# A change to a kernel

A Trainium2 kernel in raw Bass. Each change is traced through the code before it is run; then its result is given, and at the end why.

## The inputs

From the reference program:

~~~python
D_MODEL = 1024
BATCH = 1
SEQ = 2048
DEPTH = 1
CTX_LEN = 256
GRID_W = 64
CONV_WIDTH = 512
HGRN_WIDTH = 512
MIX_WIDTH = CONV_WIDTH + HGRN_WIDTH
HGRN_HEAD_DIM = 128
HGRN_HEADS = HGRN_WIDTH // HGRN_HEAD_DIM
CONV_K = 31
CONV_PAD = (CONV_K - 1) // 2
CHUNK = 64
N_EXPERTS = 16
EXPERT_FF = D_MODEL
CAPACITY_FACTOR = 2
N_MOD = 6
EPS = 1e-6
OFF_CONV_A = 0
OFF_CONV_B = OFF_CONV_A + CONV_WIDTH
OFF_Q = OFF_CONV_B + CONV_WIDTH
OFF_I = OFF_Q + HGRN_WIDTH
OFF_FF = OFF_I + HGRN_WIDTH
OFF_FB = OFF_FF + HGRN_WIDTH
OFF_G = OFF_FB + HGRN_WIDTH
IN_COLS = OFF_G + HGRN_WIDTH
kernel_name = 'hymba_conformer_hgrn2_ecmoe_dit'
_drawn_inputs = setup_inputs
def setup_inputs(seed: int = 0) -> dict:
    key = jax.random.key(seed)
    ks = jax.random.split(key, 21)
    f32 = jnp.float32
    def nrm(k, shape, scale):
        return jax.random.normal(k, shape, f32) * scale
    return {
        'x': nrm(ks[0], (BATCH, SEQ, D_MODEL), 1.0),
        'c': nrm(ks[1], (BATCH, D_MODEL), 1.0),
        'ctx': nrm(ks[2], (BATCH, CTX_LEN, D_MODEL), 1.0),
        'c_ctx': nrm(ks[3], (D_MODEL,), 1.0),
        'ada_w': nrm(ks[4], (DEPTH, D_MODEL, N_MOD * D_MODEL), D_MODEL ** -0.5),
        'ada_b': nrm(ks[5], (DEPTH, N_MOD * D_MODEL), 0.02),
        'norm1_g': 1.0 + nrm(ks[6], (DEPTH, D_MODEL), 0.02),
        'w_in': nrm(ks[7], (DEPTH, D_MODEL, IN_COLS), D_MODEL ** -0.5),
        'conv_taps': nrm(ks[8], (DEPTH, CONV_K, CONV_WIDTH), CONV_K ** -0.5),
        'conv_bias': nrm(ks[9], (DEPTH, CONV_WIDTH), 0.02),
        'conv_ln_g': 1.0 + nrm(ks[10], (DEPTH, CONV_WIDTH), 0.02),
        'conv_ln_b': nrm(ks[11], (DEPTH, CONV_WIDTH), 0.02),
        'hgrn_lb_logits': nrm(ks[12], (DEPTH + 1, 2, HGRN_WIDTH), 0.5),
        'hgrn_norm_g': 1.0 + nrm(ks[13], (DEPTH, HGRN_WIDTH), 0.02),
        'w_out': nrm(ks[14], (DEPTH, MIX_WIDTH, D_MODEL), MIX_WIDTH ** -0.5),
        'norm2_g': 1.0 + nrm(ks[15], (DEPTH, D_MODEL), 0.02),
        'router_w': nrm(ks[16], (DEPTH, D_MODEL, N_EXPERTS), D_MODEL ** -0.5),
        'w_gate': nrm(ks[17], (DEPTH, N_EXPERTS, D_MODEL, EXPERT_FF), D_MODEL ** -0.5),
        'w_up': nrm(ks[18], (DEPTH, N_EXPERTS, D_MODEL, EXPERT_FF), D_MODEL ** -0.5),
        'w_down': nrm(ks[19], (DEPTH, N_EXPERTS, EXPERT_FF, D_MODEL), EXPERT_FF ** -0.5),
        'final_g': 1.0 + nrm(ks[20], (D_MODEL,), 0.02),
    }
def setup_inputs(seed=0):
    import zlib
    import numpy as np
    out = dict(_drawn_inputs(seed))
    spreads = {}
    factors = {'ctx': 6.908,
     'c_ctx': 5.569,
     'norm1_g': 2.703,
     'conv_bias': 16.882,
     'conv_ln_g': 34.736,
     'conv_ln_b': 38.463,
     'hgrn_norm_g': 13.742,
     'final_g': 8.747,
     'norm2_g': 8.0}
    for name, (base, spread) in spreads.items():
        noise = np.random.default_rng([zlib.crc32(name.encode()), seed]).standard_normal(out[name].shape)
        drawn = base * np.exp(spread * noise) if base else spread * noise
        out[name] = __import__('jax').numpy.asarray(drawn.astype(out[name].dtype))
    for name, factor in factors.items():
        out[name] = (out[name] * factor).astype(out[name].dtype)
    return out
~~~

## The kernel

This version passes the check below. Parts that the changes do not touch are left out, as marked.

~~~python
from contextlib import ExitStack
import concourse.bass as bass
from concourse import mybir
F32 = mybir.dt.float32
BF16 = mybir.dt.bfloat16
I32 = mybir.dt.int32
U32 = mybir.dt.uint32
ACT = mybir.ActivationFunctionType
ALU = mybir.AluOpType
AX = mybir.AxisListType
P = 128
D = 1024
KD = D // P
T = 2048
TC = 256
NT = T // P
SEG = 512
# ... lines 18 to 25 left out
CH = 32
NE = 16
CAP = 2 * T // NE
EPS = 1e-6
COL_A, COL_B, COL_Q, COL_I, COL_FF, COL_FB, COL_G = [512 * j for j in range(7)]
ROWW = D + NE
NOT_A_SLOT = 1000.0
class Mem:
    def __init__(self, nc, ctx, side=None):
        self.nc, self.ctx, self.side = nc, ctx, side
    def sb(self, name, shape, dt=F32):
        return self.ctx.enter_context(self.nc.sbuf_tensor(name, shape, dt, side=self.side))
    def ps(self, name, shape, dt=F32):
        return self.ctx.enter_context(self.nc.psum_tensor(name, shape, dt))
    def sem(self, name):
        return self.nc.alloc_semaphore(name)
    def sems(self, name, n):
        return [self.sem(f"{name}{i}") for i in range(n)]
def wait(engine, sem, value):
    if not (isinstance(value, int) and value <= 0):
        engine.wait_ge(sem, value)
# ... lines 47 to 57 left out
def modulate_stage(nc, K, I, scr, CW_):
    NCH = 4
# ... lines 60 to 62 left out
    with nc.cleanup_on_exit(), ExitStack() as ctx:
# ... lines 64 to 76 left out
        junk = m.sb("junk", [P, D], BF16)
# ... lines 78 to 84 left out
        c_in, col_in, adab_in, ada_in, x_in = (m.sem("c_in"), m.sem("col_in"), m.sem("adab_in"), m.sems("ada_in", NCH + 2),
                                               m.sems("x_in", len(groups)))
        c_th, c_sil, c_mix, row_out = m.sem("c_th"), m.sem("c_sil"), m.sem("c_mix"), m.sem("row_out")
        mod_ps, mod_sb, modc_ps, modc_sb = m.sem("mod_ps"), m.sem("mod_sb"), m.sem("modc_ps"), m.sem("modc_sb")
        a1_ok, ss_ok, std_ok, rstd_ok, xn_ok = m.sem("a1_ok"), m.sem("ss_ok"), m.sem("std_ok"), m.sem("rstd_ok"), m.sem("xn_ok")
        tp_ps, hf_ok, hi_ok, lod_ok, lop_ok = (m.sem("tp_ps"), m.sem("hf_ok"), m.sem("hi_ok"), m.sem("lod_ok"),
# ... lines 91 to 113 left out
        with nc.Block() as block:
# ... lines 115 to 153 left out
            def _(act):
# ... lines 155 to 160 left out
                def square(g, j):
# ... lines 162 to 168 left out
                    if j == n - 1:
                        act.wait_ge(ss_ok, t0 + n)
                        act.wait_ge(K["const_ok"], K["n_const"])
                        nc.scalar.activation(ss[:, g, 0:n], ss[:, g, 0:n], ACT.Sqrt, bias=K["eps"][:, 0:1],
                                             scale=1.0 / D).then_inc(std_ok, 1)
# ... lines 174 to 177 left out
                for g, (t0, n) in enumerate(groups):
                    s = 0 if g else 1
                    for k in range(KD):
# ... lines 181 to 184 left out
                        nc.scalar.activation(hf[:, q % 4, 0:n * P], pt[q % 4][:, 0:n * P], ACT.Identity,
                                             bias=modc[:, k, s:s + 1], scale=A1[:, k, s:s + 1]).then_inc(hf_ok, 1)
# ... lines 187 to 256 left out
            def _(pe):
# ... lines 258 to 260 left out
                for n in range(NCH):
                    nc.tensor.matmul(pm[n][0:CH], K["ones"][0:1, 0:CH], adab[0:1, n, :], start=True, stop=False,
                                     skip_group_check=True)
# ... lines 264 to 270 left out
                def columns(q):
# ... lines 272 to 313 left out
        self.st = m.sb("wst", [P, 4, KD, P])
        self.loaded, self.hi_ok, self.lo_ok = m.sems("cw_in", 4), m.sem("cw_hi"), m.sem("cw_lo")
# ... lines 316 to 327 left out
        self.st = st[:, 0:2]
        self.hi = st[:, 2].rearrange("p k n -> p (k n)").bitcast(BF16).rearrange("p (d k n) -> p d k n", d=2, k=KD)
        self.lo = st[:, 3].rearrange("p k n -> p (k n)").bitcast(BF16).rearrange("p (d k n) -> p d k n", d=2, k=KD)
        self.loaded, self.hi_ok, self.lo_ok = m.sems("hw_in", 2), m.sem("hw_hi"), m.sem("hw_lo")
# ... lines 332 to 340 left out
def conv_stage(nc, K, I, scr, CW_, GW_):
# ... lines 342 to 346 left out
    KIND = [("v", j) for j in range(JV)] + [(what, r) for what in "qg" for r in range(HEADS * NSEG)]
# ... lines 348 to 359 left out
    with nc.cleanup_on_exit(), ExitStack() as ctx:
# ... lines 361 to 391 left out
        sx_ok, ss_ok = m.sem("sx_ok"), m.sem("css_ok")
        mu_ps, xc_ok, sq_ok, va_ps, ln_ok, rs_ok = (m.sem("mu_ps"), m.sem("xc_ok"), m.sem("sq_ok"), m.sem("va_ps"),
# ... lines 394 to 417 left out
        with nc.Block() as block:
# ... lines 419 to 473 left out
            def _(act):
# ... lines 475 to 483 left out
                def job(j):
# ... lines 485 to 490 left out
                    rows = slice(0, 1) if KIND[j][0] == "mod" else slice(0, P)
# ... lines 492 to 520 left out
                for n in range(NSEG):
# ... lines 522 to 541 left out
                    for c in range(NCT):
# ... lines 543 to 547 left out
                        nc.scalar.activation(y[:, q % 2], sl, ACT.Identity, bias=lg[:, 1, c:c + 1],
                                             scale=lg[:, 0, c:c + 1]).then_inc(yh_ok, 1)
# ... lines 550 to 561 left out
            def _(dve):
# ... lines 563 to 568 left out
                def gated(c, n):
                    q = c * NSEG + n
                    dve.wait_ge(b_th, q + 1)
                    nc.vector.scalar_tensor_tensor(u[:, c % 2, n * SEG:(n + 1) * SEG], th[:, q % 2], 1.0, pa[q % 2][:],
                                                   ALU.add, ALU.mult).then_inc(u_ok, 1)
# ... lines 574 to 763 left out
def heads_stage(nc, K, I, scr, GW_):
# ... lines 765 to 772 left out
    READ = [2, 1, 3, 0]
# ... lines 774 to 791 left out
    def X(h, i):
# ... lines 793 to 808 left out
    with nc.cleanup_on_exit(), ExitStack() as ctx:
# ... lines 810 to 816 left out
        of = m.sb("of", [P, NSEG, SEG])
# ... lines 818 to 826 left out
        S = m.sb("S", [P, 2, 2, ST, P])
# ... lines 828 to 839 left out
        pout = K["pout"]
# ... lines 841 to 857 left out
        osq_ok, ms_ps, ln_ok, rs_ok = m.sem("osq_ok"), m.sem("ms_ps"), m.sem("hln_ok"), m.sem("hrs_ok")
# ... lines 859 to 890 left out
        with nc.Block() as block:
# ... lines 892 to 992 left out
            def _(act):
# ... lines 994 to 1036 left out
                def turn(h, i):
                    h, i = at(h, i)
                    p, n = i % 2, size(i)
                    wait(act, kt_ps, U(h, i) + 1)
                    wait(act, u_ps, U(h, i - 1))
                    nc.scalar.activation(KT[:, p, 0:n], pk[:, 0:n], ACT.Copy).then_inc(kt_ok, 1)
# ... lines 1043 to 1106 left out
                def last_inverse_root(j):
                    wait(act, ln_ok, LAST * NSEG + j + 1)
                    nc.scalar.activation(lrs[j], lrs[j], ACT.Exp, scale=-0.5).then_inc(rs_ok, 1)
# ... lines 1110 to 1121 left out
            def _(dve):
# ... lines 1123 to 1157 left out
                def decay_q(h, i):
# ... lines 1159 to 1162 left out
                    wait(dve, ee_ok, X(h, i) + 1)
# ... lines 1164 to 1166 left out
                def decay_q_start(h, i):
# ... lines 1168 to 1171 left out
                    wait(dve, qh_ok, X(h, i) + 1)
                    wait(dve, es_ok, U(h, i) + 1)
                    wait(dve, o_ps, X(h, i - 1))
# ... lines 1175 to 1177 left out
                def mask(h, i):
# ... lines 1179 to 1184 left out
                    wait(dve, at_ps, X(h, i) + 1)
                    wait(dve, o_ps, X(h, i - 1))
# ... lines 1187 to 1190 left out
                def chain(h, i):
                    p = i % 2
                    wait(dve, o_ps, X(h, i - 1))
                    wait(dve, u_ps, U(h, i) + 1)
                    wait(dve, es_ok, U(h, i) + 1)
                    for n, t in enumerate(order(i)):
                        d, b, k = state(i, n)
                        rows = pu[:, t * P:(t + 1) * P]
                        wait(dve, ch_ok, C(h, i) + n)
                        if UNITS[i][1] < 0 and n == 0:
                            nc.vector.tensor_copy(S[:, d, b, k, :], rows).then_inc(ch_ok, 1)
# ... lines 1202 to 1205 left out
                def collect(h, i):
# ... lines 1207 to 1211 left out
                    wait(dve, o_ps, X(h, i) + 1)
                    if first[i]:
                        nc.vector.tensor_copy(sl, po[i % 2][:]).then_inc(o_ok, 1)
                    else:
                        j = READ.index(s)
                        wait(dve, o_ok, X(h, i))
# ... lines 1218 to 1221 left out
                        nc.vector.tensor_tensor(of[:, j], sl, po[i % 2][:], ALU.add).then_inc(o_ok, 1)
# ... lines 1223 to 1259 left out
                def last_pre(j):
                    wait(dve, g_in, 16 * HEADS)
                    wait(dve, ng_ok, HEADS)
                    wait(dve, o_ok, X(LAST, 6 + j) + 1)
                    nc.vector.scalar_tensor_tensor(gT[:, seg(j)], of[:, j], ngh[:, 0:1], gT[:, seg(j)], ALU.mult, ALU.mult)\
                        .then_inc(lp_ok, 1)
                def last_scaled(j):
                    wait(dve, lp_ok, j + 1)
                    wait(dve, rs_ok, LAST * NSEG + j + 1)
                    nc.vector.tensor_tensor(of[:, j], gT[:, seg(j)], lrs[j], ALU.mult).then_inc(hm_ok, 1)
                def last_low(j):
                    wait(dve, hmh_ok, LAST * NSEG + j + 1)
                    nc.vector.tensor_tensor(lml[j], of[:, j], lmh[j], ALU.subtract).then_inc(hml_ok, 1)
                def last_split(w):
                    rows = out_rows(w)
# ... lines 1275 to 1294 left out
            def _(pe):
                def project(h, i, mm):
                    h, i = at(h, i)
                    d, n, t0 = UNITS[i][0], size(i), tok0(i)
                    k = mm // 3
                    if mm == 0:
                        wait(pe, w_lo, h * 2 + d + 1)
                        wait(pe, th_ok, U(h, i - 1))
                    w = (whi, whi, wlo)[mm % 3][:, d, k, :]
                    x = K[("hhi", "hlo", "hhi")[mm % 3]][:, k, t0:t0 + n]
                    ins = nc.tensor.matmul(pj[i % 2][:, 0:n], w, x, start=(mm == 0), stop=(mm == 3 * KD - 1))
                    if mm == 3 * KD - 1:
                        ins.then_inc(pj_ps, 1)
# ... lines 1308 to 1315 left out
                def score(h, i, n):
# ... lines 1317 to 1320 left out
                    if n == 0:
                        wait(pe, qh_ok, X(h, i) + 1)
                        wait(pe, kx_ok, X(h, i) * 3 + 3)
                        wait(pe, at_ok, X(h, i))
# ... lines 1325 to 1344 left out
                def output(h, i, mm):
# ... lines 1346 to 1349 left out
                    if mm == 0:
                        wait(pe, at_ok, X(h, i) + 1)
                        wait(pe, qi_ok, X(h, i) + 1)
                        wait(pe, o_ok, X(h, i - 1))
# ... lines 1354 to 1357 left out
                    else:
# ... lines 1359 to 1361 left out
                        ins = nc.tensor.matmul(po[p][:, t * P:(t + 1) * P], S[:, d, b, k, :], QI[:, p, t * P:(t + 1) * P],
                                               start=False, stop=(n == ST - 1), skip_group_check=True)
# ... lines 1364 to 1369 left out
                for i in range(1, 3):
                    for mm in range(3 * KD):
                        project(0, i, mm)
                transposes(0, 0)
                def one(h, prev, cur, nxt):
                    for i in range(NU):
                        ahead = there(i + 3, prev, cur, nxt)
                        for mm in range(ST):
                            if cur:
                                update(h, i, mm)
                            if ahead:
                                project(h, i + 3, mm)
                        for mm in range(2 * ST):
                            if there(i - 1, prev, cur, nxt):
                                output(h, i - 1, mm)
                            if ahead and mm < ST:
                                project(h, i + 3, ST + mm)
# ... lines 1387 to 1392 left out
                        for n in range(ST * BLK):
                            if ahead:
                                project(h, i + 3, 2 * ST + n)
# ... lines 1396 to 1413 left out
                wait(pe, at_ok, X(LAST, NU))
# ... lines 1415 to 1417 left out
def out_products(nc, K, p, c, ks, last_mx):
    cols = slice(c * SEG, (c + 1) * SEG)
    for k in range(KD)[ks]:
        hi, lo = (K["out_mx"][p][:, part, k, :] if k < KD - 1 else last_mx[:, part] for part in range(2))
        out = K["pout"][p][:, c, :]
# ... lines 1423 to 1426 left out
class Selection:
    NCK = P // NE
    W = T // (P // NE)
    STEPS = 15
    EARLY = 4
    def __init__(self, m):
# ... lines 1433 to 1438 left out
        self.before = m.sb("before", [P, P], BF16)
# ... lines 1440 to 1443 left out
        self.x1_out, self.row_out = m.sems("x1_out", 2), m.sems("orow_out", 2)
# ... lines 1445 to 1449 left out
    def second_gate(self, nc, pe, K, part):
        for i in part:
            n, k = divmod(i, KD)
            row = K["pout"][0][0:1, n, :]
# ... lines 1454 to 1459 left out
    def constants(self, nc, pool, K):
        nc.gpsimd.iota(self.apart[:], [[0, self.NCK], [1, NE]], base=P, channel_multiplier=-1).then_inc(self.cst, 1)
# ... lines 1462 to 1464 left out
        pool.wait_ge(self.same_ok, 2)
        nc.gpsimd.affine_select(out=self.before[:], in_=self.same[:], compare_op=ALU.is_ge, fill=0.0, base=-1,
                                pattern=[[1, P]], channel_multiplier=-1).then_inc(self.cst, 1)
    def same_expert(self, nc, dve):
        dve.wait_ge(self.cst, 1)
        nc.vector.tensor_scalar(self.apart[:], self.apart[:], NE - 1, None, ALU.bitwise_and).then_inc(self.same_ok, 1)
        dve.wait_ge(self.same_ok, 1)
        nc.vector.tensor_scalar(self.same[:], self.apart[:], 0.0, None, ALU.is_equal).then_inc(self.same_ok, 1)
def outproj_stage(nc, K, I, scr, SEL):
    with nc.cleanup_on_exit(), ExitStack() as ctx:
# ... lines 1475 to 1480 stand in the diff
        n2r = m.sb("n2r", [P, D])
        xt = m.sb("xt", [P, 2, D])
        mx = K["out_mx"]
        t1 = m.sb("t1", [P, 2, D])
        x1 = m.sb("x1", [P, 2, D])
        junk = m.sb("ojunk", [P, D])
        st = m.sb("st", [P, 2, 4])
        h2 = m.sb("h2", [P, 2, D])
        row32 = m.sb("row", [P, 2, ROWW], I32)
        row = row32[:].bitcast(BF16)
        prob = row32[:, :, D:ROWW].bitcast(F32)
        h2T = m.sb("h2T", [P, D])
        nm = m.sb("nm", [P, 2, 4])
        pe_ = m.sb("pexp", [P, 2, NE])
        pout = K["pout"]
        ptp = m.ps("ptp", [P, 2, SEG])
        ppr = m.ps("ppr", [P, SEG])
# ... lines 1498 to 1503 stand in the diff
        out_ps, t1_ok, x1_ok, ss_ok, sd_ok, rs_ok, hn_ok, h2_ok = (
            m.sems("oo_ps", 2), m.sems("ot1", 2), m.sems("ox1", 2), m.sems("oss", 2), m.sems("osd", 2),
            m.sems("ors", 2), m.sems("ohn", 2), m.sems("oh2", 2))
        hi_ok, lo_ok, tp_ps, tp_ok, lg_ps, mx_ok, ex_ok, ri_ok, pr_ok = (
# ... lines 1508 to 1513 stand in the diff
            def two(i):
                step(i * 2 + 2, 0, i + 1, (True, True, True))
                step(i * 2 + 3, 1, i + 1, (True, True, True))
            step(0, 0, 0, (True, False, False))
            step(1, 1, 0, (True, True, False))
            peeled(engine, NT // 2 - 2, two)
            step(NT - 2, 0, NT // 2 - 1, (True, True, True))
            last(engine, NT // 2 - 1)
        def tile_rows(ap, t):
            return ap[bass.ds(t * P, P), :]
        with nc.Block() as block:
            @block.sync
            def _(sp):
                def load_mixed(t, p, n):
                    wait(sp, out_ps[p], n)
                    sp.dma_start(mx[p][:, :, 0:KD - 1], scr["mixed"][bass.ds(t, 1), :, :, 0:KD - 1, :]
                                 .rearrange("t p a c j -> (t p) a c j")).then_inc(m_in[p], 16)
                def load_x(t, p, n):
                    wait(sp, x1_ok[p], n)
                    sp.dma_start(xt[:, p], tile_rows(I["x"][0], t)).then_inc(x_in[p], 16)
                def store_x1(t, p, n):
                    wait(sp, x1_ok[p], n + 1)
                    sp.dma_start(tile_rows(scr["y"], t), x1[:, p]).then_inc(x1_out[p], 16)
                def store_row(t, p, n):
                    wait(sp, pr_ok[p], n + 1)
                    wait(sp, lo_ok[p], n + 1)
                    sp.dma_start(tile_rows(scr["rows"], t), row32[:, p]).then_inc(row_out[p], 16)
                for t in range(2):
                    load_x(t, t, 0)
                def two(i):
                    for p in range(2):
# ... lines 1545 to 1548 left out
                        if not (isinstance(i, int) and i == 0):
# ... lines 1550 to 1558 left out
                    store_row(NT - 2 + p, p, NT // 2 - 1)
            @block.gpsimd
            def _(pool):
                nc.gpsimd.memset(rw[:, :, NE:CH], 0.0).then_inc(rz_ok, 1)
                SEL.constants(nc, pool, K)
            @block.scalar
            def _(act):
                nc.scalar.activation(whi[:, 6:8], K["out_st"][:, 6:8], ACT.Copy).then_inc(w_hi, 1)
                for j, r in enumerate((0, 2, 1)):
                    act.dma_start(mrow[:, j], scr["modrows"][2 * r:2 * r + 2, :].rearrange("a n -> (a n)")
# ... lines 1569 to 1574 stand in the diff
                    wait(act, ss_ok[p], n + 1)
                    nc.scalar.activation(st[:, p, 1:2], st[:, p, 0:1], ACT.Sqrt, bias=K["eps"][:, 0:1], scale=1.0 / D)\
                        .then_inc(sd_ok[p], 1)
                def cast(p, n):
                    wait(act, h2_ok[p], n + 1)
                    wait(act, row_out[p], n * 16)
                    nc.scalar.activation(row[:, p, 0:D], h2[:, p], ACT.Copy).then_inc(hi_ok[p], 1)
                def turn(p, n):
                    wait(act, tp_ps[p], n + 1)
                    wait(act, lt_ps[1 - p], n + p)
                    nc.scalar.activation(h2T[:], ptp[:].rearrange("p a j -> p (a j)"), ACT.Copy).then_inc(tp_ok[p], 1)
                def partial(p, n):
                    wait(act, lt_ps[p], n + 1)
# ... lines 1588 to 1594 stand in the diff
                        turn(p, n - 1)
                        partial(p, n - 1)
                        route(p, n - 1)
                    if have[1]:
# ... lines 1599 to 1617 stand in the diff
                for w in range(2, 4):
                    ks = slice(2 * w, 2 * w + 2)
                    wait(dve, w_hi, w - 2)
                    nc.vector.tensor_tensor(wlo[:, ks], K["out_st"][:, ks], whi[:, ks], ALU.subtract).then_inc(w_lo, 1)
                SEL.same_expert(nc, dve)
                nc.vector.tensor_reduce(pick[:], K["ident"][:].rearrange("p (g e) -> p e g", e=CH)[:, 0:NE, :], AX.X, ALU.add)\
                    .then_inc(pick_ok, 1)
                wait(dve, g_in, 16)
                def scales():
# ... lines 1627 to 1635 stand in the diff
                    wait(dve, t1_ok[p], n + 1)
                    wait(dve, x1_out[p], n * 16)
                    wait(dve, ss_ok[p], n)
                    nc.vector.tensor_tensor(x1[:, p], xt[:, p], t1[:, p], ALU.add).then_inc(x1_ok[p], 1)
                def front(t, p, n):
                    wait(dve, sd_ok[p], n + 1)
# ... lines 1642 to 1648 stand in the diff
                    nc.vector.tensor_tensor(h2[:, p], h2[:, p], mrow[:, 2], ALU.add).then_inc(h2_ok[p], 1)
                def low(p, n):
                    wait(dve, hi_ok[p], n + 1)
# ... lines 1652 to 1663 stand in the diff
                    if have[0]:
# ... lines 1665 to 1689 stand in the diff
                    if c == 0:
                        wait(pe, m_in[p], n * 16)
                        wait(pe, t1_ok[p], n)
                    if start and p == 0:
                        if c == 0:
                            for other in range(2):
                                out_products(nc, K, 1, other, slice(2, 4), mine)
                        for w in range(2, 4):
                            wait(pe, w_lo, w - 1)
                            last = out_products(nc, K, p, c, slice(2 * w, 2 * w + 2), mine)
                    else:
# ... lines 1701 to 1729 stand in the diff
                    if have[0]:
                        project(t, p, n, 0)
                    if have[2]:
                        turn(p, n - 1)
                        project(t, p, n, 1, slice(0, 4))
                        logits(p, n - 1)
                        project(t, p, n, 1, slice(4, KD))
# ... lines 1737 to 1755 stand in the diff
                wait(pe, zp_ok, NT)
                for p in range(2):
                    last = nc.tensor.transpose(ppr[:, p * P:(p + 1) * P], SEL.Z[:, p], K["ident"][:])
                last.then_inc(pt_ps, 1)
class ExpertWeights:
    FH = SEG
    NB = 6
    NS = 3
    HALVES = 2 * NB
    HEAD_START = 6
    HALF_OF = [0, 0, 1, 1, 0, 1]
    def __init__(self, m, I):
        self.mats = [I["w_gate"], I["w_up"], I["w_gate"], I["w_up"], I["w_down"], I["w_down"]]
        self.st = m.sb("mwst", [P, self.NS, KD, self.FH])
        self.hi = m.sb("mwhi", [P, self.NB, KD, self.FH], BF16)
        self.lo = m.sb("mwlo", [P, self.NB, KD, self.FH], BF16)
        self.loaded, self.hi_ok, self.lo_ok = m.sems("mw_in", self.NS), m.sem("mw_hi"), m.sems("mw_lo", self.NS)
    def load(self, sp, e, b):
        src = self.mats[b][0, bass.ds(e, 1), :, :].rearrange("e (k p) n -> p (e k) n", p=P)
        c = self.HALF_OF[b] * self.FH
        sp.dma_start(self.st[:, b % self.NS], src[:, :, c:c + self.FH]).then_inc(self.loaded[b % self.NS], 16)
    def first_low(self, nc, pool, r):
        b, ks = self.half(r)
        pool.wait_ge(self.hi_ok, r + 1)
        nc.gpsimd.tensor_tensor(self.lo[:, b, ks], self.st[:, b, ks], self.hi[:, b, ks], ALU.subtract).then_inc(self.lo_ok[b], 1)
    def half(self, r):
        return r // 2, slice(r % 2 * KD // 2, (r % 2 + 1) * KD // 2)
def list_rows(nc, dve, K, e0, e1, done, before):
    R, hv, pcol = K["R"][:, e0:e1], K["hi"][:, e0:e1], K["pcol"][:, 0:1]
    tv = K["tcol"][:].rearrange("p c h -> p (c h)").unsqueeze(1).broadcast_to([P, e1 - e0, NT])
# ... lines 1786 to 1790 left out
def topk_stage(nc, K, I, scr, EW, SEL):
    NCK, W, STEPS = SEL.NCK, SEL.W, SEL.STEPS
    with nc.cleanup_on_exit(), ExitStack() as ctx:
        m = Mem(nc, ctx)
        pr, onesw, same, before = SEL.pr, SEL.onesw, SEL.same, SEL.before
# ... lines 1796 to 1807 left out
        sT = near.sb("sT", [P, NE, NCK, 2])
# ... lines 1809 to 1817 left out
        with nc.Block() as block:
            @block.scalar
            def _(act):
                for r in range(EW.HEAD_START):
                    b, ks = EW.half(r)
                    act.wait_ge(EW.loaded[b], 16)
                    nc.scalar.activation(EW.hi[:, b, ks], EW.st[:, b, ks], ACT.Copy).then_inc(EW.hi_ok, 1)
                for n in range(2):
                    act.wait_ge(g_ps, n + 1)
                    nc.scalar.activation(grow[:, n], K["pout"][0][0:1, n, :], ACT.Copy).then_inc(g_sb, 1)
            @block.sync
            def _(sp):
                for i in range(2):
                    sp.wait_ge(SEL.x1_out[i], 16 * NT // 2)
# ... lines 1832 to 1835 left out
                sp.dma_start(scr["modrows"][6:8, :].rearrange("(a n) e -> a n e", a=1), grow[:]).then_inc(g_out, 16)
# ... lines 1837 to 1846 left out
            def _(dve):
                nc.vector.memset(acc[:, 0, 3:4], 0.0).then_inc(t_ok, 1)
                for b in range(STEPS):
# ... lines 1850 to 1854 left out
                    for j in range(3):
# ... lines 1856 to 1858 left out
                        nc.vector.tensor_scalar(tmp[:, j], pr[:], cand[:, p, j:j + 1], None, ALU.is_ge, ALU.add,
                                                accum_out=cnt3[:, p, j:j + 1]).then_inc(cnt_ok, 1)
# ... lines 1861 to 1864 left out
                    nc.vector.tensor_reduce(acc[:, 1 - p, 3:4], acc[:, p], AX.X, ALU.max).then_inc(t_ok, 1)
                thr = acc[:, STEPS % 2, 3:4]
                dve.wait_ge(t_ok, STEPS + 1)
                nc.vector.tensor_scalar(gt[:], pr[:], thr, None, ALU.is_gt, ALU.add, accum_out=cnt[:, 0:1])\
                    .then_inc(fin, 1)
                nc.vector.tensor_scalar(eq[:], pr[:], thr, None, ALU.is_equal, ALU.add, accum_out=cnt[:, 1:2])\
# ... lines 1871 to 1916 left out
def moe_stage(nc, K, I, scr, EW, out):
    NB, NS, HALVES, HEAD_START = EW.NB, EW.NS, EW.HALVES, EW.HEAD_START
    wst, whi, wlo, w_in, w_hi, w_lo = EW.st, EW.hi, EW.lo, EW.loaded, EW.hi_ok, EW.lo_ok
    with nc.cleanup_on_exit(), ExitStack() as ctx:
        m = Mem(nc, ctx)
        rows32 = m.sb("mrows", [P, 2, ROWW], I32)
        rows = rows32[:].bitcast(BF16)
# ... lines 1924 to 1949 left out
        oh0_ok, ls_ok = m.sem("oh0_ok"), m.sem("ls_ok")
        oh_ok, id_ps, idf_ok, id_ok, idc_ok, gt_ok = (m.sem("oh_ok"), m.sem("id_ps"), m.sem("idf_ok"), m.sem("id_ok"),
                                                      m.sem("idc_ok"), m.sem("gt_ok"))
        got, tx_ps, tx_ok, xt_in = m.sem("got"), m.sem("tx_ps"), m.sems("tx_ok", 2), m.sem("xt_in")
# ... lines 1954 to 1957 left out
        fg_in, yt_in, yt_sq, yt_sd, yt_rs, yt_ok, yt_out = (m.sem("fg_in"), m.sems("yt_in", 4), m.sem("yt_sq"), m.sem("yt_sd"),
# ... lines 1959 to 1966 left out
        junk = wlo[:, 0:2].rearrange("p b k n -> p (b k n)").bitcast(F32)
# ... lines 1968 to 1970 left out
        def experts(engine, prep, body, last=None):
# ... lines 1972 to 1974 left out
        with nc.Block() as block:
            @block.sync
            def _(sp):
# ... lines 1978 to 1997 left out
                def row_group(g):
                    for t in range(4 * g, 4 * g + 4):
                        sp.dma_start(row_tile(t), scr["y"][t * P:(t + 1) * P, :]).then_inc(yt_in[g], 16)
# ... lines 2001 to 2059 left out
            def _(act):
                def turn(j):
                    wait(act, tx_ps, 2 * j + 1)
                    nc.scalar.activation(xhi[:, 4 * j:4 * j + 4, :], ptx[0][:], ACT.Copy).then_inc(tx_ok[0], 1)
# ... lines 2064 to 2074 left out
                def hidden(e, j, nxt):
# ... lines 2076 to 2080 left out
                    nc.scalar.activation(thb[:, j % 2], pgu[j % 2][:, 0, :], ACT.Tanh, scale=0.5).then_inc(mth_ok, 1)
# ... lines 2082 to 2086 left out
                def row_squares(n):
# ... lines 2088 to 2093 left out
                    nc.scalar.activation(junk[:, 0:D], row_tile(t), ACT.Square, scale=D ** -0.5,
                                         accum_out=msq[:, t:t + 1]).then_inc(yt_sq, 1)
# ... lines 2096 to 2099 left out
                def gathered_squares(q):
# ... lines 2101 to 2104 left out
                    nc.scalar.activation(junk[:, D:D + SEG], ygat[:, s, c * SEG:(c + 1) * SEG], ACT.Square, scale=D ** -0.5,
                                         accum_out=msq[:, NT + q:NT + q + 1]).then_inc(yg_sq, 1)
                def gathered_deviation(s):
                    wait(act, yg_ms, s + 1)
                    nc.scalar.activation(rst[:, NT + s:NT + s + 1], msq[:, NT + 2 * s:NT + 2 * s + 1], ACT.Sqrt,
                                         bias=K["eps"][:, 0:1]).then_inc(yg_sd, 1)
# ... lines 2111 to 2130 left out
            def _(dve):
# ... lines 2132 to 2146 left out
                def numbers(e):
# ... lines 2148 to 2155 left out
                def turn(j):
                    wait(dve, tx_ps, 2 * j + 2)
                    nc.vector.tensor_copy(xlo[:, 4 * j:4 * j + 4, :], ptx[1][:]).then_inc(tx_ok[1], 1)
# ... lines 2159 to 2197 left out
                def gathered(q):
                    s, c = q // 2, q % 2
                    half = ygat[:, s, c * SEG:(c + 1) * SEG]
                    wait(dve, yg_in, 32)
                    wait(dve, y_ok, LAST * 4 + q + 1)
                    nc.vector.tensor_tensor(half, half, ysb[:, s, c * SEG:(c + 1) * SEG], ALU.add).then_inc(yg_ok, 1)
# ... lines 2204 to 2251 left out
            def _(pe):
# ... lines 2253 to 2265 left out
                def turn(j):
                    wait(pe, got, 32)
                    for part in range(2):
                        wait(pe, tx_ok[part], j)
                        for k in range(4):
                            for s in range(2):
                                c = part * D + (4 * j + k) * P
                                last = nc.tensor.transpose(ptx[part][:, k, s * P:(s + 1) * P], rows[:, s, c:c + P],
                                                           K["identb"][:])
                        last.then_inc(tx_ps, 1)
# ... lines 2276 to 2325 left out
def build(nc, I, out, debug=False):
    kind = "ExternalOutput" if debug else "Internal"
    scr = {
        "modrows": nc.dram_tensor("s_modrows", [8, SEG], F32, kind=kind).ap(),
        "q": nc.dram_tensor("s_q", [HEADS, P, T], F32, kind=kind).ap(),
        "g": nc.dram_tensor("s_g", [HEADS, P, T], F32, kind=kind).ap(),
        "v": nc.dram_tensor("s_v", [HEADS, P, TC // P + NT, P], F32, kind=kind).ap(),
        "mixed": nc.dram_tensor("s_mixed", [NT, P, 2, KD, P], BF16, kind=kind).ap(),
        "rows": nc.dram_tensor("s_rows", [T, ROWW], I32, kind=kind).ap(),
        "y": nc.dram_tensor("s_y", [T, D], F32, kind=kind).ap(),
# ... lines 2336 to 2361 left out
            K["pout"] = [Mem(nc, selecting).ps(f"pout{i}", [P, 2, SEG]) for i in range(2)]
# ... lines 2363 to 2400 left out
~~~

## The check

Each version is built for the chip and then run in the instruction-level simulator with its race detector on. The run must end, and the outputs must be finite and agree with the reference within bounds. A version can fail by a data race, a semaphore race, a deadlock, NaN or inf, wrong values, a read of memory that it has not written, or a refusal by the build. The simulator fills memory that was never written with NaN and refuses most reads of bytes that still belong to an earlier tile.

## Change 1, to the kernel above

~~~diff
--- before.py
+++ after.py
@@ -1475,6 +1475,11 @@
         m = Mem(nc, ctx)
         whi, wlo = K["out_hi"], K["out_lo"]
         rw = m.sb("rw", [P, KD, CH])
+        rwA = m.sb("rwA", [P, KD, CH])
+        mcol = m.sb("mcol", [P, 4, KD])
+        shb = m.sb("shb", [P, KD, P])
+        crow = m.sb("crow", [P, NE])
+        lgs = m.sb("lgs", [P, 2, NE])
         pick = m.sb("pick", [P, NE])
         lgT = m.sb("lgT", [P, 2, P])
         mrow = m.sb("mrow", [P, 3, D])
@@ -1498,6 +1503,7 @@
         plgb = m.ps("plg", [P, SEG])
         plg = [plgb[:, 0:NE], ppr[:, 2 * P:2 * P + NE]]
         plgT = [bank[:, 3 * P:4 * P] for bank in (plgb, ppr)]
+        pcr = plgb[:, P:P + NE]
         g_in, s_in, rw_in, w_hi, w_lo = m.sem("og_in"), m.sem("os_in"), m.sem("orw_in"), m.sem("ow_hi"), m.sem("ow_lo")
         sc_ok = m.sem("osc_ok")
         x_in, m_in = m.sems("ox_in", 2), m.sems("om_in", 2)
@@ -1508,6 +1514,9 @@
             m.sems("ohi", 2), m.sems("olo", 2), m.sems("otp", 2), m.sems("otc", 2), m.sems("olg", 2), m.sems("omx", 2),
             m.sems("oex", 2), m.sems("ori", 2), m.sems("opr", 2))
         pt_ps, zp_ok = m.sem("oppt"), m.sem("ozp")
+        mc_in, mc_ok, cr_ps, cr_ok, ls_ok = m.sem("omc_in"), m.sem("omc_ok"), m.sem("ocr_ps"), m.sem("ocr_ok"), m.sems("ols", 2)
+        half_ps, hx_ok, hs_ok, hb_ok = m.sem("ohalf_ps"), m.sem("ohx"), m.sem("ohs"), m.sem("ohb")
+        FH = [slice(c * SEG, (c + 1) * SEG) for c in range(2)]
         pick_ok, rz_ok, lt_ps, lt_ok = m.sem("opick"), m.sem("orz"), m.sems("oltp", 2), m.sems("oltc", 2)
         x1_out, row_out = SEL.x1_out, SEL.row_out
         def steps(engine, step, last):
@@ -1569,6 +1578,11 @@
                                   .partition_broadcast(P)).then_inc(s_in if j else g_in, 16)
                 act.dma_start(n2r[:], I["norm2_g"][0].partition_broadcast(P)).then_inc(s_in, 16)
                 act.dma_start(rw[:, :, 0:NE], I["router_w"][0].rearrange("(k p) e -> p k e", p=P)).then_inc(rw_in, 16)
+                with nc.allow_non_contiguous_dma(reason="three rows of 1024 numbers into columns"):
+                    for j, r in enumerate((2, 1)):
+                        act.dma_start(mcol[:, j], scr["modrows"][2 * r:2 * r + 2, :].rearrange("a n -> (a n)")
+                                      .rearrange("(k p) -> p k", p=P)).then_inc(mc_in, 16)
+                    act.dma_start(mcol[:, 2], I["norm2_g"][0].rearrange("(k p) -> p k", p=P)).then_inc(mc_in, 16)
                 def front(t, p, n):
                     wait(act, x1_ok[p], n + 1)
                     nc.scalar.activation(junk[:], x1[:, p], ACT.Square, accum_out=st[:, p, 0:1]).then_inc(ss_ok[p], 1)
@@ -1588,7 +1602,7 @@
                     nc.scalar.activation(lgT[:, p], plgT[p], ACT.Copy).then_inc(lt_ok[p], 1)
                 def route(p, n):
                     wait(act, mx_ok[p], n + 1)
-                    nc.scalar.activation(pe_[:, p], plg[p], ACT.Exp, bias=nm[:, p, 0:1], accum_out=nm[:, p, 1:2])\
+                    nc.scalar.activation(pe_[:, p], lgs[:, p], ACT.Exp, bias=nm[:, p, 0:1], accum_out=nm[:, p, 1:2])\
                         .then_inc(ex_ok[p], 1)
                 def step(t, p, n, have):
                     if have[2]:
@@ -1599,19 +1613,30 @@
                         cast(1 - p, n - 1 + p)
                     if have[0]:
                         front(t, p, n)
+                def front_halves(p, n):
+                    wait(act, hx_ok, 1)
+                    nc.scalar.activation(junk[:, FH[0]], x1[:, p, FH[0]], ACT.Square, accum_out=st[:, p, 3:4]).then_inc(hs_ok, 1)
+                    wait(act, x1_ok[p], n + 1)
+                    nc.scalar.activation(junk[:, FH[1]], x1[:, p, FH[1]], ACT.Square, accum_out=st[:, p, 0:1])\
+                        .then_inc(ss_ok[p], 1)
+                    wait(act, ss_ok[p], n + 1)
+                    wait(act, hb_ok, 1)
+                    nc.scalar.activation(st[:, p, 1:2], st[:, p, 0:1], ACT.Sqrt, bias=st[:, p, 3:4], scale=1.0 / D)\
+                        .then_inc(sd_ok[p], 1)
                 def last(engine, n):
                     turn(1, n - 1)
                     partial(1, n - 1)
                     cast(0, n)
-                    front(NT - 1, 1, n)
                     turn(0, n)
+                    partial(0, n)
                     route(1, n - 1)
-                    partial(0, n)
+                    route(0, n)
+                    front_halves(1, n)
                     turn(1, n)
-                    route(0, n)
+                    nc.scalar.preload_act_table(ACT.Exp)
                     partial(1, n)
+                    route(1, n)
                     cast(1, n)
-                    route(1, n)
                 steps(act, step, last)
             @block.vector
             def _(dve):
@@ -1627,9 +1652,22 @@
                     wait(dve, s_in, 48)
                     nc.vector.scalar_tensor_tensor(mrow[:, 1], mrow[:, 1], 1.0, n2r[:], ALU.add, ALU.mult).then_inc(sc_ok, 1)
                     wait(dve, sc_ok, 1)
+                    wait(dve, mc_in, 48)
+                    nc.vector.scalar_tensor_tensor(mcol[:, 3], mcol[:, 0], 1.0, mcol[:, 2], ALU.add, ALU.mult).then_inc(mc_ok, 1)
+                    nc.vector.tensor_copy(shb[:], mcol[:, 1].unsqueeze(2).broadcast_to([P, KD, P])).then_inc(mc_ok, 1)
+                    wait(dve, mc_ok, 2)
+                    wait(dve, rw_in, 16)
+                    wait(dve, rz_ok, 1)
+                    nc.vector.tensor_tensor(rwA[:], rw[:], mcol[:, 3].unsqueeze(2).broadcast_to([P, KD, CH]), ALU.mult)\
+                        .then_inc(mc_ok, 1)
+                def shift_logits():
+                    wait(dve, cr_ps, 1)
+                    nc.vector.tensor_copy(crow[:], pcr).then_inc(cr_ok, 1)
+                    wait(dve, cr_ok, 1)
                 def gated(t, p, n):
                     wait(dve, out_ps[p], n + 1)
                     wait(dve, x1_ok[p], n)
+                    wait(dve, tp_ps[p], n)
                     nc.vector.tensor_tensor(t1[:, p], pout[p][:].rearrange("p a j -> p (a j)"), mrow[:, 0], ALU.mult)\
                         .then_inc(t1_ok[p], 1)
                     wait(dve, x_in[p], n * 16 + 16)
@@ -1642,7 +1680,7 @@
                     nc.vector.reciprocal(st[:, p, 2:3], st[:, p, 1:2]).then_inc(rs_ok[p], 1)
                     wait(dve, rs_ok[p], n + 1)
                     wait(dve, x1_ok[p], n + 1)
-                    wait(dve, tp_ps[p], n)
+                    wait(dve, hi_ok[p], n)
                     nc.vector.scalar_tensor_tensor(h2[:, p], x1[:, p], st[:, p, 2:3], mrow[:, 1], ALU.mult, ALU.mult)\
                         .then_inc(hn_ok[p], 1)
                     wait(dve, hn_ok[p], n + 1)
@@ -1652,12 +1690,17 @@
                     nc.vector.tensor_tensor(row[:, p, D:2 * D], h2[:, p], row[:, p, 0:D], ALU.subtract).then_inc(lo_ok[p], 1)
                 def route(t, p, n):
                     wait(dve, lg_ps[p], n + 1)
-                    nc.vector.tensor_reduce(nm[:, p, 0:1], plg[p], AX.X, ALU.max, negate=True).then_inc(mx_ok[p], 1)
+                    wait(dve, rs_ok[p], n + 1)
+                    wait(dve, ex_ok[p], n)
+                    nc.vector.scalar_tensor_tensor(lgs[:, p], plg[p], st[:, p, 2:3], crow[:], ALU.mult, ALU.add).then_inc(ls_ok[p], 1)
+                    wait(dve, ls_ok[p], n + 1)
+                    nc.vector.tensor_reduce(nm[:, p, 0:1], lgs[:, p], AX.X, ALU.max, negate=True).then_inc(mx_ok[p], 1)
                     wait(dve, ex_ok[p], n + 1)
                     nc.vector.reciprocal(nm[:, p, 2:3], nm[:, p, 1:2]).then_inc(ri_ok[p], 1)
                     wait(dve, ri_ok[p], n + 1)
                     nc.vector.tensor_scalar(SEL.Z[:, p, bass.ds(n * NE, NE)], pe_[:, p], nm[:, p, 2:3], None, ALU.mult)\
                         .then_inc(zp_ok, 1)
+                def share(p, n):
                     nc.vector.tensor_scalar(prob[:, p, :], pe_[:, p], nm[:, p, 2:3], None, ALU.mult)\
                         .then_inc(pr_ok[p], 1)
                 def step(t, p, n, have):
@@ -1665,25 +1708,56 @@
                         gated(t, p, n)
                     if isinstance(t, int) and t == 0:
                         scales()
+                    if isinstance(t, int) and t == 1:
+                        shift_logits()
                     if have[2]:
                         route(t - 2, p, n - 1)
+                        share(p, n - 1)
                     if have[1]:
                         low(1 - p, n - 1 + p)
                     if have[0]:
                         front(t, p, n)
+                def gated_half(c, p, n):
+                    if c == 0:
+                        wait(dve, half_ps, 1)
+                        wait(dve, x1_ok[p], n)
+                        wait(dve, tp_ps[p], n)
+                    else:
+                        wait(dve, out_ps[p], n + 1)
+                    nc.vector.tensor_tensor(t1[:, p, FH[c]], pout[p][:, c, :], mrow[:, 0, FH[c]], ALU.mult).then_inc(t1_ok[p], 1)
+                    if c == 0:
+                        wait(dve, x_in[p], n * 16 + 16)
+                        wait(dve, x1_out[p], n * 16)
+                        wait(dve, ss_ok[p], n)
+                    wait(dve, t1_ok[p], n + 1 + c)
+                    nc.vector.tensor_tensor(x1[:, p, FH[c]], xt[:, p, FH[c]], t1[:, p, FH[c]], ALU.add)\
+                        .then_inc(x1_ok[p] if c else hx_ok, 1)
                 def last(engine, n):
                     low(0, n)
-                    gated(NT - 1, 1, n)
+                    gated_half(0, 1, n)
+                    route(NT - 3, 1, n - 1)
+                    share(1, n - 1)
+                    route(NT - 2, 0, n)
+                    wait(dve, hs_ok, 1)
+                    nc.vector.tensor_scalar(st[:, 1, 3:4], st[:, 1, 3:4], 1.0 / D, EPS, ALU.mult, ALU.add).then_inc(hb_ok, 1)
+                    gated_half(1, 1, n)
+                    share(0, n)
                     front(NT - 1, 1, n)
-                    route(NT - 3, 1, n - 1)
-                    route(NT - 2, 0, n)
+                    route(NT - 1, 1, n)
                     low(1, n)
-                    route(NT - 1, 1, n)
+                    share(1, n)
                 steps(dve, step, last)
                 wait(dve, pt_ps, 1)
                 nc.vector.tensor_copy(SEL.pr[:], ppr[:, 0:2 * P]).then_inc(sc_ok, 1)
             @block.tensor
             def _(pe):
+                def shift_products():
+                    wait(pe, rw_in, 16)
+                    wait(pe, mc_ok, 3)
+                    for k in range(KD):
+                        last = nc.tensor.matmul(pcr, shb[:, k, :], rw[:, k, 0:NE], start=(k == 0), stop=(k == KD - 1),
+                                                skip_group_check=True)
+                    last.then_inc(cr_ps, 1)
                 def project(t, p, n, c, ks=slice(0, KD)):
                     start = isinstance(n, int) and n == 0
                     mine = K["last_mx"][:, :, bass.ds(t * P, P)]
@@ -1701,29 +1775,28 @@
                         last = out_products(nc, K, p, c, slice(4, KD) if start else ks, mine)
                     if c == 1 and ks.stop == KD:
                         last.then_inc(out_ps[p], 1)
+                    if c == 0 and isinstance(t, int) and t == NT - 1:
+                        last.then_inc(half_ps, 1)
                 def turn(p, n):
-                    wait(pe, h2_ok[p], n + 1)
+                    wait(pe, x1_ok[p], n + 1)
                     wait(pe, tp_ok[1 - p], n + p)
                     for k in range(KD):
-                        last = nc.tensor.transpose(ptp[:, k // 4, (k % 4) * P:(k % 4 + 1) * P], h2[:, p, k * P:(k + 1) * P],
+                        last = nc.tensor.transpose(ptp[:, k // 4, (k % 4) * P:(k % 4 + 1) * P], x1[:, p, k * P:(k + 1) * P],
                                                    K["ident"][:])
                     last.then_inc(tp_ps[p], 1)
                 def logits(p, n):
-                    if isinstance(n, int) and n == 0:
-                        wait(pe, rw_in, 16)
-                        wait(pe, rz_ok, 1)
                     wait(pe, tp_ok[p], n + 1)
                     wait(pe, lt_ok[p], n)
                     for k in range(KD):
                         g = k % 4 * CH
-                        last = nc.tensor.matmul(plgT[p][g:g + CH], rw[:, k, :], h2T[:, k * P:(k + 1) * P], start=(k < 4),
+                        last = nc.tensor.matmul(plgT[p][g:g + CH], rwA[:, k, :], h2T[:, k * P:(k + 1) * P], start=(k < 4),
                                                 stop=(k >= 4), skip_group_check=True)
                     last.then_inc(lt_ps[p], 1)
                 def gathered(p, n):
                     if isinstance(n, int) and n == 0:
                         wait(pe, pick_ok, 1)
                     wait(pe, lt_ok[p], n + 1)
-                    wait(pe, ex_ok[p], n)
+                    wait(pe, ls_ok[p], n)
                     nc.tensor.matmul(plg[p], lgT[:, p], pick[:], start=True, stop=True, skip_group_check=True)\
                         .then_inc(lg_ps[p], 1)
                 def step(t, p, n, have):
@@ -1737,19 +1810,23 @@
                         gathered(p, n - 1)
                     elif have[0]:
                         project(t, p, n, 1)
+                        if t == 0:
+                            shift_products()
                 def last(engine, n):
                     project(NT - 1, 1, n, 0)
                     turn(1, n - 1)
-                    project(NT - 1, 1, n, 1, slice(0, 4))
+                    project(NT - 1, 1, n, 1, slice(0, 2))
                     logits(1, n - 1)
-                    project(NT - 1, 1, n, 1, slice(4, KD))
+                    turn(0, n)
+                    project(NT - 1, 1, n, 1, slice(2, 4))
                     gathered(1, n - 1)
-                    turn(0, n)
+                    logits(0, n)
+                    project(NT - 1, 1, n, 1, slice(4, 6))
+                    gathered(0, n)
+                    project(NT - 1, 1, n, 1, slice(6, KD))
                     wait(pe, t1_ok[0], n + 1)
                     SEL.second_gate(nc, pe, K, range(SEL.EARLY))
-                    logits(0, n)
                     turn(1, n)
-                    gathered(0, n)
                     logits(1, n)
                     gathered(1, n)
                 steps(pe, step, last)
~~~

### Trace

1. Hunks, in order.
 - Allocations: `rwA`, `mcol`, `shb` (4 KiB per partition), `crow`, `lgs`.
 - `pcr = plgb[:, P:P + NE]`: columns 128 to 143 of the bank that also holds `plg[0]` (0 to 15) and `plgT[0]` (384 to 511).
 - New semaphores `mc_*`, `cr_*`, `ls_ok`, `half_ps`, `hx_ok`, `hs_ok`, `hb_ok`.
 - ACT: three column DMAs, `route` reads `lgs`, `front_halves`, a new `last`.
 - DVE: `rwA`, `shift_logits`, an x1 guard in `gated`, `front` on `hi_ok`, a scaled `route`, `share`, `gated_half`, a new `last`.
 - PE: `shift_products`, `turn` on x1, `logits` with `rwA`, `gathered` on `ls_ok`, a new `last`.

2. Is the algebra the same? Before, the logits were (x1·r·A + s)·rw, with A = (1+scale)·norm2_g. Now they are r·(x1·(A·rw)) + s·rw. The row order `(0, 2, 1)` puts scale at 2 and shift at 1, and `mcol` uses `(2, 1)` likewise. The layout `(k p) -> p k` matches that of `rw`. `shb` as the stationary operand gives all 128 output rows the sum over p and k of shift·rw. The values agree up to fp32 rounding.

3. Who writes the new operands before their first read? `mc_in` reaches 48 after three DMAs. The scale product and `shb` make `mc_ok` 2, and `rwA` makes it 3, after `rw_in` 16 and `rz_ok` 1. `shift_products` waits for `mc_ok` 3 before any `logits`, so the waits removed from `logits` are covered. DVE reaches `scales` after `gated(0, 0, 0)`, which needs `out_ps[0]`; PE posts that before `shift_products`. There is no cycle here.

4. Is x1 protected now that PE transposes it? `gated(t, p, n)` gains `wait(dve, tp_ps[p], n)`. At t=2, n=1, PE posts `tp_ps[0]` 1 between the halves of `project(2, 0, 1)`, before `out_ps[0]` 2, so the wait can be met. ACT's square is covered by `ss_ok` and the store by `x1_out`. For h2, PE no longer reads it, and `hi_ok[p]` covers ACT's cast.

5. `lgs`, `nm` and `pe_`: `ex_ok[p] >= n` protects `lgs` from being overwritten under Exp. `st[:, p, 2:3]` is guarded by `rs_ok[p] >= n + 1`, and the following `front` on the same engine comes after `ls_ok`. `share(1, 6)` reads `pe_` before DVE's `route(1, 7)` posts the `mx_ok` that lets ACT rewrite it. `prob` is written after `low`, whose `hi_ok` follows the `row_out` wait in `cast`. These hold.

6. The tail, n=7.
 - PE finishes c=0 and posts `half_ps`; `turn(1, 6)` needs `x1_ok[1]` 7 and `tp_ok[0]` 7, both past. `logits(1, 6)` and `turn(0, 7)` need `tp_ok[1]` 7.
 - ACT does `turn(1, 6)`, `partial(1, 6)`, `cast(0, 7)`, `turn(0, 7)`, `partial(0, 7)`, then both routes.
 - DVE does `low(0, 7)`, half 0, `route(1, 6)`, `route(0, 7)`, then waits on `hs_ok`, which ACT posts after its second route. PE posts `out_ps[1]` 8 without needing any of that half's results.
 - Half 1 gives `t1_ok[1]` 9, matching `n + 1 + c`, and `x1_ok[1]` 8. PE's `turn(1, 7)` follows.

 No deadlock appears. DVE reads pout[1] half 0 while PE writes half 1; each is 512 fp32, so the banks differ.

7. Split square: sum1/D + EPS becomes the Sqrt bias, with sum2·(1/D) as the scaled input, so the total is right. DVE's second half follows `hs_ok`, which follows `hx_ok`, so both halves of x1 are ordered before `x1_ok[1]` 8.

8. Bank plgb in steady state: DVE reads `plg[0]` in `route(0, n)`. The next PE write there is `logits(0, n+1)`, which waits for `tp_ok[0]`, posted by ACT's `turn` after ACT's `route(0, n)`, itself behind `mx_ok`. That is ordered. In the tail ACT's `route(1, 6)` precedes `turn(1, 7)`, which covers ppr too.

9. Now the one extra reader of that bank: `nc.vector.tensor_copy(crow[:], pcr)` in DVE's step 1. It posts `cr_ok`, and the only printed wait on `cr_ok` is DVE's own. Does anything hold PE's next write of plgb, `logits(0, 0)` in step 2, until this read is done?
 - `logits(0, 0)` waits on `tp_ok[0] >= 1` and `lt_ok[0] >= 0`.
 - `tp_ok[0]` comes from ACT's `turn(0, 0)`, which needs `tp_ps[0]` 1 and stands behind ACT's `cast(0, 0)` (`h2_ok[0]` 1, DVE step 0) and `front(1, 1, 0)` (`x1_ok[1]` 1, `ss_ok`).
 - `x1_ok[1]` 1 is posted by the last instruction of `gated(1, 1, 0)`, which precedes `shift_logits` on DVE.
 - PE's `turn(0, 0)` needs `x1_ok[0]` 1, and `project(2, 0, 1, 0)` needs `t1_ok[0]` 1 and `m_in[0]` 32, both without the copy.

10. Can the left-out sync lines close it? The printed load and store functions wait on `out_ps`, `x1_ok`, `pr_ok` and `lo_ok`. The latter two occur together in `store_row`, whose first `pr_ok` itself needs `logits(0, 0)`, so it cannot stand before the load feeding step 2. The other waits precede the copy. No printed path runs from the copy to `logits(0, 0)`.

11. Is the pair a conflict although the bytes differ (128 to 143 against 384 to 511)? The Trainium skill's PSUM page says a TensorE write and a VectorE read in one bank and quadrant collide even at disjoint columns, and rules that guarding is by bank and quadrant. `logits` writes all four quadrants; the copy reads all 128 partitions. In likely time the copy ends first, since ACT's 1024-wide square and its table work intervene, but that is duration, not an order.

12. Remaining places: `pcr` is a closed group before `logits` clears the bank's bits, so its value is not hurt by them. Each new two-input operation has at most one PSUM tensor. Space growth is about 5.5 KiB per partition; the total cannot be formed from the printed lines. The builder's acceptance of `preload_act_table` cannot be judged here.

13. Weighing: arithmetic, counts and the tail close. The open point is the unguarded read of `pcr` against `logits(0, 0)` in the same bank. The former `h2_ok` wait would not have covered it either, as `h2_ok[0]` 1 precedes step 1. The forecast is a PSUM bank race; the doubt is whether a detector that looks only at overlap in time or at bytes would pass it.

Verdict before the run: it fails with a data race (chance of passing: 40 in 100).

### Result

The version failed with a data race.

~~~text
PsumBankConflict: PSUM bank conflict (core 0): PE WRITE(plg) and the earlier DVE READ(plg) both use PSUM bank 7, partitions 0-31, and nothing orders them: the earlier instruction is DVE instruction #1087 and engine PE is only synchronized with DVE instructions through #1086.
Prior Instruction I-9748 : DVE TensorCopy wait:S[ocr_ps]>=1 out=[dt.float32@crow_set:[[16, 128], [1, 16]]] in=[dt.float32@plg_set+128:[[512, 128], [1, 16]]]  update:S[ocr_ok]++1
Current Instruction I-10120 :  PE Matmult wait:S[otc0]>=1 out=[dt.float32@plg_set+384:[[512, 32], [1, 128]]] in=[dt.float32@h2T_set:[[1024, 128], [1, 128]], dt.float32@rwA_set:[[256, 128], [1, 32]]] start_tensor_calc=True stop_tensor_calc=False tile_size=(128, 32) tile_position=(0, 0) 
~~~

## Trying a fix

Step 9 found this fault: DVE instruction #1087 is the `tensor_copy` of `pcr`, the write at `plg_set+384` is `logits(0, 0)`, and PE is ordered only through #1086. PE must wait for `cr_ok` 1 before its first logits matmul, the next writer of that bank.

~~~diff
--- before.py
+++ after.py
@@ -1786,4 +1786,6 @@
                     last.then_inc(tp_ps[p], 1)
                 def logits(p, n):
+                    if isinstance(n, int) and n == 0:
+                        wait(pe, cr_ok, 1)
                     wait(pe, tp_ok[p], n + 1)
                     wait(pe, lt_ok[p], n)
~~~

The copy's completion now precedes every later PE write of `plgb`. DVE can reach the copy after `out_ps[1]` 1 and `cr_ps` 1, both posted by PE before step 2, so no cycle arises; `cr_ok` rises only once, so the count holds. The removed waits used the same `n == 0` test, likely true in the peeled first round. Later reads of both logits banks appear ordered; a second hidden fault in the tail is the remaining risk. Chance of passing: 87 in 100.

The patched version passed the check.

The pass confirms that `wait(pe, cr_ok, 1)` orders the copy before the first `logits` write; the patched version was not run on a chip. It cures the fault and keeps the whole change. PE gives up the freedom to start those matmuls before the copy ends, and the wait in `logits(1, 0)` is redundant. Calling `shift_logits` before `gated(1, 1, 0)` would also order them. The forecast guessed at the left-out `peeled`.

## Why change 1 failed

The rule that decides is the PSUM page's: two engines in one bank and quadrant need an order even at disjoint columns. Before the change nobody read `pcr`, so these lines needed no such order; `cr_ok` was awaited only by DVE itself.

On a chip the order is equally absent, and the PSUM page says overlap raises `PSUM_COLLISION` and spoils reads. ACT's square, square root and copy of 1024 columns lie between, so actual overlap looks unlikely; not run.

The trace in hindsight. Step 9 decided it, one instruction short of the copy, and step 11 supplied the bank rule. The first result settles step 13's doubt about a detector that looks only at bytes or at overlap in time.

Step 9 is false in one count: "`m_in[0]` 32". The wait is `n * 16` with n = 1, so 16; the path is unchanged. Step 12's "about 5.5 KiB" is 1024 + 128 + 4096 + 64 + 128 = 5440 bytes, 5.3 KiB.

Step 10 rested partly on left-out sync lines. The patched version settles step 12's doubts about space and `preload_act_table` for the build.

To carry over. When a change puts a one-time result into spare columns of a PSUM bank already in use, check that the next access by another engine anywhere in that bank and quadrant waits, directly or through a chain, for the completion of the read that drains it; a chain that ends at the instruction before that read is not enough.
